# A change to a kernel

A Trainium2 kernel in Tile. Each change is traced through the code before it is run; then its result is given, and at the end why.

## The inputs

From the reference program:

~~~python
D_MODEL = 1024
BATCH = 1
SEQ = 1024
DEPTH = 1
HEAD_DIM = 64
N_HEADS_NA = 8
N_HEADS_DIL = 8
N_HEADS = N_HEADS_NA + N_HEADS_DIL
D_NA = N_HEADS_NA * HEAD_DIM
D_DIL = N_HEADS_DIL * HEAD_DIM
D_MIX = D_NA + D_DIL
D_FF = 2816
GRID_W = 64
NA_KH = 8
NA_KW = 16
NA_COL_BLOCK = 16
NA_COL_SPAN = 32
DIL_PATTERNS = ((128, 1), (512, 4), (2048, 16))
DIL_QBLOCK = 128
T5_BUCKETS = 32
T5_MAX_DIST = 1024
NORM_EPS = 1e-6
MASK_VALUE = -1e30
kernel_name = 'hybrid_na_dilated_macaron_layer'
_drawn_inputs = setup_inputs
def setup_inputs(seed: int = 0) -> dict:
    key = jax.random.key(seed)
    ks = jax.random.split(key, 20)
    def nrm(k, shape, scale):
        return jax.random.normal(k, shape, jnp.float32) * scale
    def gain(k, shape):
        return 1.0 + 0.05 * jax.random.normal(k, shape, jnp.float32)
    return {
        'x': nrm(ks[0], (BATCH, SEQ, D_MODEL), 1.0),
        'ffn1_pre_g': gain(ks[1], (DEPTH, D_MODEL)),
        'ffn1_w_gate': nrm(ks[2], (DEPTH, D_MODEL, D_FF), D_MODEL ** -0.5),
        'ffn1_w_up': nrm(ks[3], (DEPTH, D_MODEL, D_FF), D_MODEL ** -0.5),
        'ffn1_w_down': nrm(ks[4], (DEPTH, D_FF, D_MODEL), D_FF ** -0.5),
        'ffn1_post_g': gain(ks[5], (DEPTH, D_MODEL)),
        'mix_pre_g': gain(ks[6], (DEPTH, D_MODEL)),
        'w_qkv': nrm(ks[7], (DEPTH, D_MODEL, 3 * D_MIX), D_MODEL ** -0.5),
        'na_rel_bias': nrm(ks[8], (DEPTH, N_HEADS_NA, 2 * NA_KH - 1, 2 * NA_KW - 1), 0.5),
        't5_rel_bias': nrm(ks[9], (N_HEADS_DIL, T5_BUCKETS), 0.5),
        'na_out_g': gain(ks[10], (DEPTH, D_NA)),
        'dil_out_g': gain(ks[11], (DEPTH, D_DIL)),
        'w_out': nrm(ks[12], (DEPTH, D_MIX, D_MODEL), D_MIX ** -0.5),
        'mix_post_g': gain(ks[13], (DEPTH, D_MODEL)),
        'ffn2_pre_g': gain(ks[14], (DEPTH, D_MODEL)),
        'ffn2_w_gate': nrm(ks[15], (DEPTH, D_MODEL, D_FF), D_MODEL ** -0.5),
        'ffn2_w_up': nrm(ks[16], (DEPTH, D_MODEL, D_FF), D_MODEL ** -0.5),
        'ffn2_w_down': nrm(ks[17], (DEPTH, D_FF, D_MODEL), D_FF ** -0.5),
        'ffn2_post_g': gain(ks[18], (DEPTH, D_MODEL)),
    }
def setup_inputs(seed=0):
    import zlib
    import numpy as np
    out = dict(_drawn_inputs(seed))
    spreads = {}
    factors = {'ffn2_post_g': 3.675}
    for name, (base, spread) in spreads.items():
        noise = np.random.default_rng([zlib.crc32(name.encode()), seed]).standard_normal(out[name].shape)
        drawn = base * np.exp(spread * noise) if base else spread * noise
        out[name] = jnp.asarray(drawn.astype(out[name].dtype))
    for name, factor in factors.items():
        out[name] = (out[name] * factor).astype(out[name].dtype)
    return out
~~~

## The kernel

This version passes the check below. Parts that the changes do not touch are left out, as marked.

~~~python
from collections import deque
from contextlib import ExitStack
import numpy as np
import concourse.bass as bass
import concourse.tile as tile
from concourse import mybir
from concourse.masks import make_identity
F32 = mybir.dt.float32
F32R = mybir.dt.float32r
I32 = mybir.dt.int32
AF = mybir.ActivationFunctionType
ALU = mybir.AluOpType
PSUM = bass.MemoryType.PSUM
SP, POOL, DVE, ACT = [getattr(mybir.EngineType, e) for e in ("SP", "Pool", "DVE", "Activation")]
SEQ, D, DFF = 1024, 1024, 2816
P, T = 128, 512
KD = D // P
NF, NPAIR = DFF // P, DFF // P // 2
EPS = 1e-6
NEG = -1e30
NP = 4
VW = 130
RW = 132
# ... lines 24 to 26 left out
PASSES = ((A11, B11), (A12, B21), (S2, T2), (S1, T1), (S4, B22), (S3, T3), (A22, T4))
# ... lines 28 to 31 left out
        self.todo = deque()
        self.units, self.fillers = deque(), deque()
        self.left, self.rate, self.debt = 0, 0, 0
        self.steps, self.sums, self.pace = deque(), deque(), 1
# ... lines 36 to 62 left out
    def fill(self, n):
        for _ in range(min(n, len(self.fillers))):
            self.fillers.popleft()()
    def behind(self, f, *engines):
        with ExitStack() as st:
            for e in engines:
                st.enter_context(self.tc.issue_after(next(
                    i for i in reversed(self.nc.cur_bb.bb.instructions) if i.engine == e)))
            f()
class Weights:
    def __init__(self, c, srcs):
        self.c, self.srcs, self.raw, self.ready = c, deque(srcs), deque(), deque()
    def fetch(self):
        if self.srcs:
            raw = self.c.wp.tile([P, 1024], F32, tag="raw", name="wraw", bufs=2)
            self.c.nc.sync.dma_start(raw, self.srcs.popleft())
            self.raw.append(raw)
    def prepare(self):
        c, nc = self.c, self.c.nc
        raw = self.raw.popleft()
        hi, lo = [c.wp.tile([P, 1024], F32R, tag=t, name="w" + t, bufs=4) for t in ("hi", "lo")]
# ... lines 84 to 87 left out
    def next(self, ready=2):
# ... lines 89 to 93 left out
def rstd_turns(c, ss, n, more=None):
    nc, k = c.nc, ss.shape[1]
    h, y, e = [c.small.tile([P, 4], F32, tag=t, name=t)[:, :k] for t in ("v", "y", "e")]
    def begin():
        if more is not None:
            nc.vector.scalar_tensor_tensor(h, ss, 0.5 / n, more, op0=ALU.mult, op1=ALU.add)
        else:
            x = ss
            if len(ss.shape) == 3:
                nc.vector.tensor_add(h, ss[:, :, 0], ss[:, :, 1])
                x = h
            nc.vector.tensor_scalar(h, x, 0.5 / n, 0.5 * EPS, op0=ALU.mult, op1=ALU.add)
        nc.vector.tensor_scalar(y.bitcast(I32), h.bitcast(I32), 1, None, op0=ALU.logical_shift_right)
        nc.vector.tensor_scalar(y.bitcast(I32), y.bitcast(I32), -1.0, float(0x5F3759DF - 2**22 - 2**31),
                                op0=ALU.mult, op1=ALU.add)
# ... lines 109 to 116 left out
def rstd_of(c, ss, n, more=None):
    y, turns = rstd_turns(c, ss, n, more)
# ... lines 119 to 125 left out
def transpose_in(c, x, hi, lo, tag="tr", pool=None):
    nc = c.nc
    ps = (pool or c.pst).tile([P, 4, P], F32, tag=tag, name="trp")
# ... lines 129 to 132 left out
class Operand:
    def __init__(self, c, gain, which):
        self.c, self.gain, self.x, self.parts, self.wait, self.open = c, gain, {}, {}, deque(), 0
# ... lines 136 to 138 left out
    def second(self):
        for b in (S1, S2, S3, S4, A22):
            self.x[b] = [self.c.xb.tile([P, 4, T], F32R, tag=f"x{b}{i}", name=f"x{b}{i}") for i in range(2)]
# ... lines 142 to 144 left out
    def squares(self, ts, xs, junk=None):
        c = self.c
        ss = c.small.tile([P, 4], F32, tag="ss", name="ss")
        xns = [None if junk is not None else c.xp.tile([P, D], F32, tag="xn", name="xn", bufs=c.xn) for _ in ts]
        for i, (x, xn) in enumerate(zip(xs, xns)):
            sumsq(c, x, ss[:, i:i + 1], xn if junk is None else junk)
        return ts, xs, xns, ss
    def scale(self, ts, xs, xns, ss):
        r = rstd_of(self.c, ss[:, :len(ts)], D)
        for i, n in enumerate(zip(ts, xs, xns)):
            self.c.sums.append(lambda i=i, n=n: self.tile(*n, r[:, i:i + 1]))
    def tile(self, t, x, xn, r):
        c, nc = self.c, self.c.nc
        if xn is None:
            xn = c.xp.tile([P, D], F32, tag="xn", name="xn", bufs=c.xn)
        nc.vector.scalar_tensor_tensor(xn, x, r, self.gain, op0=ALU.mult, op1=ALU.mult)
        a1, a2 = xn[:, :T], xn[:, T:]
        if t < 4:
            nc.gpsimd.dma_start(self.saved[t], xn)
            self.parts[t] = deque(((A11, a1), (A12, a2)))
        else:
            self.wait.append((t, a1, a2))
            self.sums()
    def sums(self):
# ... lines 169 to 172 left out
        t, a1, a2 = self.wait.popleft()
        x1 = c.xp.tile([P, D], F32, tag="x1", name="x1", bufs=c.deep)
# ... lines 175 to 178 left out
        add, sub = nc.vector.tensor_add, nc.vector.tensor_sub
# ... lines 180 to 183 left out
    def put(self, t):
        for i in range(5 if t >= 4 else 2):
            self.c.steps.append(lambda: self.one(t))
    def one(self, t):
        while not self.parts.get(t):
            self.c.sums.popleft()()
        b, src = self.parts[t].popleft()
        cols = slice(t % 4 * P, t % 4 * P + P)
# ... lines 192 to 204 left out
def nat_mm(c, acc, x, t, k, ws, start, stop):
    sl, cols = slice(t * P, (t + 1) * P), slice(k % 2 * T, k % 2 * T + T)
    hi, lo = ws[k // 2]
# ... lines 208 to 215 left out
def nat_weights(c, ready=2):
    return [c.w.next(ready) for _ in range(2)]
def nat_fillers(c, x, part, halves):
    for g in halves:
        ws = []
        for t in range(4):
            acc = []
            for k in range(4):
                def filler(g=g, t=t, k=k, ws=ws, acc=acc):
                    ws.extend(() if ws else nat_weights(c, 1))
                    acc.extend(() if acc else [nat_bank(c)])
# ... lines 227 to 229 left out
                c.fillers.append(filler)
    return ws
class RightSums:
    def __init__(self, c, pairs):
        self.c, self.pairs, self.r = c, pairs, {}
    def load(self, i):
        c = self.c
        if i < len(self.pairs):
            r = self.r[i] = c.tj.tile([P, 4, T], F32, tag="r", name="tr")
            l, u = self.pairs[i][0]
            c.nc.sync.dma_start(r[:, 0:4:3, :], l)
            c.nc.sync.dma_start(r[:, 1:3, :], u)
    def steps(self):
        return [lambda: self.load(0)] + [lambda i=i: self.c.behind(lambda: self.sums(i), DVE)
                                                for i in range(len(self.pairs))]
    def sums(self, i):
        nc, r = self.c.nc, self.r.pop(i)
        nc.vector.tensor_sub(r[:, 0:2], r[:, 1:3], r[:, 0:2])
        nc.vector.tensor_sub(r[:, 2], r[:, 2], r[:, 0])
        nc.vector.tensor_sub(r[:, 3], r[:, 3], r[:, 2])
        nc.gpsimd.dma_start(self.pairs[i][1].rearrange("j p x -> p j x"), r)
        self.load(i + 1)
# ... lines 252 to 258 stand in the diff
            r = self.raw[b] = c.wg.tile([P, 4, T], F32, tag="r", name="wraw")
# ... lines 260 to 268 stand in the diff
    def mm(self, ps, w, i, a, go_on=False, cols=slice(0, T)):
        hi, lo = w
        xhi, xlo = self.op.x[a]
        for k in range(4):
            sl = slice(k * P, (k + 1) * P)
            mm3(self.c, ps[:, cols], hi[:, i, sl], lo[:, i, sl], xhi[:, k, cols], xlo[:, k, cols],
                not go_on and k == 0, k == 3, go_on)
            if k % 2:
                self.c.step()
    def bank(self):
        return self.c.psm.tile([P, T], F32, tag="mm", name="mmp")
    def keep(self, ps, tag):
        s = self.c.sp.tile([P, T], F32, tag=tag, name=tag)
        self.c.nc.scalar.copy(s, ps)
        return s
# ... lines 284 to 294 stand in the diff
        self.fetch_left(1)
    def ahead(self, begun=(), ready=None):
        c, nc = self.c, self.c.nc
        late = None
        self.begun = dict(enumerate(begun))
        if 0 not in self.w:
            self.split_left(0)
        for b in range(self.early):
# ... lines 303 to 315 stand in the diff
                s1 = None if b >= len(begun) else a
                if s1 is not None:
                    a = self.bank()
                self.mm(a, w, 1, A12, s1 is None)
                self.sink.first(b, a, True, *(() if s1 is None else (s1,)))
            c.tick()
        if ready:
            c.behind(self.begin, DVE, ACT)
        late()
    def save(self, b, a):
        self.kept[b], s1 = self.c.dr.tile([P, T], F32, name="s1d"), self.keep(a, "s1")
        self.c.nc.gpsimd.dma_start(self.kept[b], s1)
        return s1
    def prepare(self, b):
# ... lines 330 to 332 left out
        r, w = self.raw.pop(b), self.w.setdefault(b, {})
        t2 = self.c.wt.tile([P, 1, T], F32, tag="t", name="traw")
        def direct():
            if b >= self.early:
                w["g"] = self.split(r[:, 0:4:3, :], "g")
# ... lines 338 to 340 left out
        def second():
            w[T2] = self.split(t2, "t", self.c.wt)
        def sums():
            w[T1] = self.split(r[:, 0:2, :], "m")
        def rest():
            w[B22] = self.split(r[:, 2:4, :], "n")
            self.fetch(b + 2)
        return direct, second, sums, rest
    def begin(self):
        direct, second, *self.more = self.prepare(0)
        direct()
        second()
# ... lines 353 to 355 left out
    def run(self, final=None):
        c, nc, sp = self.c, self.c.nc, self.c.sp
        last = None
        for b in range(self.n):
            w, early = self.w.pop(b), b < self.early
            direct, second, sums, rest = self.prepare(b + 1)
# ... lines 362 to 408 left out
class GatePairs:
# ... lines 410 to 413 left out
    def first(self, b, ps, keep, s1=None):
# ... lines 415 to 424 left out
    def tile(self):
        return self.c.cp.tile([P, T], F32, tag="g1", name="sg", bufs=3)
    def second(self, b, ps, u2):
        c, nc = self.c, self.c.nc
        sg = self.sg.pop(b)
        if u2 is None:
            g = sg
            nc.vector.tensor_mul(g, ps, sg)
        else:
            t = c.cp.tile([P, T], F32, tag="t", name="sgt", bufs=1)
            nc.sync.dma_start(t, sg)
            g = self.tile()
            nc.vector.tensor_add(g, ps, u2)
            nc.vector.tensor_mul(g, g, t)
        nc.gpsimd.dma_start(self.g[A12 if b % 2 else A11][b // 2], g)
        self.got[b, 0] = g
    def last(self, b, gate, up):
# ... lines 442 to 448 left out
        a11, a12, a21, a22 = [self.got.pop(k) for k in ((b - 1, 0), (b, 0), (b - 1, 1), (b, 1))]
# ... lines 450 to 456 left out
            nc.gpsimd.dma_start(self.g[k][i], v)
class Passes:
    def __init__(self, c, n, left, right, take, last=None):
        self.c, self.left, self.right, self.take = c, left, right, take
        self.own = not isinstance(left, Operand)
        groups = [list(range(i, min(i + 4, n))) for i in range(0, n, 4)]
        self.groups = [groups] * 6 + [last or groups]
# ... lines 464 to 483 stand in the diff
            nc.vector.tensor_sub(w[side][:, 1, :m], raw[:, :m], w[side][:, 0, :m].bitcast(F32))
        for j, i in enumerate(ids):
            lhs = [w[0][:, h, j, :] for h in range(2)] if self.own else [h[:, i, :] for h in self.left.x[a]]
            self.ready.append((lhs, [w[-1][:, h, j, :] for h in range(2)]))
    def run(self, *which, upto=6):
        c = self.c
        for p in which:
            chained = PASSES[p][0] in CHAINED
# ... lines 492 to 494 left out
            for gi, g in enumerate(groups):
                while self.todo and self.todo[0][0] <= upto and len(self.ready) < len(g) + 3:
                    self.fetch()
                ops = [self.ready.popleft() for _ in g]
                end = gi == len(groups) - 1
                for t in range(4):
# ... lines 501 to 503 left out
                    for j, ((ahi, alo), (bhi, blo)) in enumerate(ops):
# ... lines 505 to 513 left out
def combine(c, halves, rows, wide=False):
    nc = c.nc
    w = 4 * VW if wide else T
    first = c.ha.tile([P, 4, 2, w], F32, tag="ha", name="ha")
    second = c.second = c.hb.tile([P, 4, 2, w], F32, tag="hb", name="hb")
# ... lines 519 to 551 left out
class Finish:
    def __init__(self, c, src, dst, gain, op):
        self.c, self.src, self.dst, self.gain, self.op = c, src, dst, gain, op
# ... lines 555 to 558 left out
    def load(self):
        c = self.c
        self.xt = [c.xp.tile([P, D], F32, tag="xl", name="xl", bufs=4) for _ in range(4)]
        for t in range(4):
            c.nc.sync.dma_start(self.xt[t], self.src[4 + t])
        self.q = c.small.tile([P, 4], F32, tag="q", name="q", bufs=1)
    def end(self, t, h):
# ... lines 566 to 569 left out
        for g, queue in enumerate((nc.sync, nc.scalar)):
            sl = slice(g * T, g * T + T)
            nc.vector.scalar_tensor_tensor(x[:, sl], h[:, sl], r, x[:, sl], op0=ALU.mult, op1=ALU.add)
            queue.dma_start(self.dst[t][:, sl], x[:, sl])
    def scale(self, t0, n):
        r = rstd_of(self.c, self.ss[:, t0:t0 + n], D)
        self.r = {**getattr(self, "r", {}), **{t0 + i: r[:, i:i + 1] for i in range(n)}}
    def rest(self, ts, h):
        c, nc = self.c, self.c.nc
        xs = [c.xp.tile([P, D], F32, tag="x", name="x") for t in ts]
        for t, x in zip(ts, xs):
            nc.gpsimd.dma_start(x, self.src[t])
        def add(t, x):
            nc.vector.scalar_tensor_tensor(x, h(t), self.r[t], x, op0=ALU.mult, op1=ALU.add)
            nc.gpsimd.dma_start(self.dst[t], x)
        c.sums.extend([lambda: None] * 2 + [lambda t=t, x=x: add(t, x) for t, x in zip(ts, xs)])
        if self.op is not None:
            c.sums.append(lambda: self.op.norm(ts, xs))
def bias_consts():
    d = np.arange(-255, 256)
    def bucket(rel):
        n = np.abs(rel)
        large = 8 + (np.log(np.maximum(n, 1) / 8.0) / np.log(128.0) * 8).astype(np.int64)
        large = np.minimum(large, 15)
        return np.where(rel > 0, 16, 0) + np.where(n < 8, n, large)
    onehot = np.zeros((32, 1022), np.float32)
    onehot[bucket(d), np.arange(511)] = 1.0
    onehot[bucket(4 * d), 511 + np.arange(511)] = 1.0
    lncount = np.empty((1, 1022), np.float32)
    lncount[0, :511] = np.where(np.abs(d) <= 64, 0.0, NEG)
    cnt = (np.abs(d) <= 64).astype(np.int64) + (d % 4 == 0)
    lncount[0, 511:] = np.where(cnt > 0, np.log(np.maximum(cnt, 1)), NEG)
    c = np.arange(P) % 8
    e = np.arange(8)
    m = np.zeros((P, 16, 3, 8), np.float32)
# ... lines 605 to 638 stand in the diff
    def first(self, b, ps, keep):
        self.put(b, 0, 0, ps)
    def second(self, b, ps, u2):
        c = self.c
        k = c.cp.tile([P, T], F32, tag="g1", name="k")
        c.nc.vector.tensor_add(k, ps, u2)
        self.put(b, 1, 0, k)
    def last(self, b, q, k):
        self.put(b, 0, 1, q)
        self.put(b, 1, 1, k)
    def put(self, b, kind, h, x):
        c, nc = self.c, self.c.nc
        p = QK_ORDER[b]
        e = c.sp.tile([P, 2, T], F32R, tag="qk", name="qk", bufs=c.qkbufs)
        strip = kind == 0 and p < NP
        parts = [e[:, 0], e[:, 1]]
        if kind and p >= NP:
            x = x.rearrange("p (t c) -> p c t", c=4)
            parts = [e[:, j].rearrange("p (c t) -> p c t", c=4) for j in range(2)]
        if kind == 0:
            sc = e[:, 1].bitcast(F32)
            if strip:
                nc.scalar.activation(sc.rearrange("p (s r c) -> p r s c", r=8, s=8),
                                     x.rearrange("p (r s c) -> p r s c", r=8, s=8), AF.Copy, scale=0.125)
            else:
                nc.scalar.activation(sc, x, AF.Copy, scale=0.125)
            x = sc
        nc.scalar.copy(parts[0], x)
        nc.vector.tensor_sub(parts[1], x, parts[0].bitcast(F32))
        d = c.qk[p][kind]
        if not strip and not (kind and p >= NP):
            nc.gpsimd.dma_start(d[:, :, h * T:(h + 1) * T], e.bitcast(F32))
            return
        for j in range(2):
            if strip:
                dst = d[:, j].rearrange("p (s r c) -> p s (r c)", s=8, r=16)[:, :, h * 64:h * 64 + 64]
                nc.gpsimd.dma_start(dst, e[:, j].bitcast(F32).rearrange("p (s x) -> p s x", s=8))
            else:
                dst = d[:, j].rearrange("p (c h t) -> p h c t", c=4, h=2)[:, h]
                nc.gpsimd.dma_start(dst, parts[j].bitcast(F32))
# ... lines 679 to 701 left out
        for _, _, _, neg, ex, out in self.rows:
# ... lines 703 to 712 left out
def dil_values(c, pool, p, n):
# ... lines 714 to 716 left out
    v, at = c.v[1], c.v[1].offset + (p - NP) * VW
# ... lines 718 to 730 left out
class DilPair:
# ... lines 732 to 752 left out
    def unit(self, hd, st, q, g, part, quad, un, po):
# ... lines 754 to 756 left out
        first = quad * 4 + un * 2
        def scores():
# ... lines 759 to 762 left out
            for j in range(2):
# ... lines 764 to 771 left out
                else:
# ... lines 773 to 775 left out
                    x0 = k0 - blk * P + 128
# ... lines 777 to 782 left out
                neg = self.ob[:, blk, VW + hd:VW + hd + 1] if part else self.sa[:, blk, hd:hd + 1]
                u.rows.append((out, bias, sj, neg, ex, pj))
        def outs():
            if un == 0:
                po.append(c.pso.tile([P, 4, 65], F32, tag="o", name="po"))
# ... lines 788 to 811 left out
    def merge(self):
# ... lines 813 to 816 left out
        na, nb = sa, obn[:, :, VW:RW]
# ... lines 818 to 826 left out
        def sums():
# ... lines 828 to 847 left out
def put_values(c, g, t, x):
    for i in range(2):
        if g:
            dst = c.v[1].rearrange("(m c i) f -> m i c f", c=4, i=16)[2 * t + i]
        else:
            dst = c.v[0].rearrange("(s r c) f -> r s c f", s=8, r=16)[2 * t + i]
        c.nc.gpsimd.dma_start(dst, x[i * 64:i * 64 + 64])
def na_bias(c, p, hd):
    nb = c.gp.tile([P, 2, 384], F32, tag="g", name="nb")
# ... lines 857 to 866 left out
def na_unit(c, p, hd, s, og, vs, st, nb, stt, po, done):
# ... lines 868 to 871 left out
    def scores():
        ps = c.pss.tile([P, 512], F32, tag="s", name="sp")
        pv = ps[:, :n * P].rearrange("p (r e) -> p r e", r=16)
# ... lines 875 to 884 left out
    def outs():
        if i4 == 0:
            po.append(c.pso.tile([P, 4, 65], F32, tag="o", name="po"))
# ... lines 888 to 901 left out
class GroupNorm:
    def __init__(self, c, og, b0, gain, strip, ot):
        self.c, self.og, self.b0, self.gain, self.strip, self.ot = c, og, b0, gain, strip, ot
    def squares(self, cols, part=0):
# ... lines 906 to 914 left out
        self.r, turns = rstd_turns(self.c, self.ss if parts == 2 else self.ss[:, :, 0], 512)
        return turns
    def scale(self):
        def one(i):
            o = self.og[:, self.b0 + i, :]
            self.c.nc.vector.scalar_tensor_tensor(o, o, self.r[:, i:i + 1], self.gain, op0=ALU.mult, op1=ALU.mult)
        return [lambda i=i: one(i) for i in range(4)]
    def put(self, i):
        c, nc, b, ot = self.c, self.c.nc, self.b0 + i, self.ot
        o = self.og[:, b, :]
        if not self.strip:
            hi, lo = [ot[b // 4][:, j, :, b % 4 * P:b % 4 * P + P] for j in range(2)]
            transpose_in(c, o, hi, lo)
            return
        ps = c.pst.tile([P, 4, P], F32, tag="tr", name="trp")
        for j in range(4):
            nc.tensor.transpose(ps[:, j, :], o[:, j * P:(j + 1) * P], c.ident)
        for hf in range(2):
            src = ps[:, :, hf * 64:hf * 64 + 64].rearrange("p k (r c) -> p k r c", r=8)
            hi, lo = [ot[hf][:, j].rearrange("p k (r s c) -> p k r s c", r=8, s=8)[:, :, :, b, :] for j in range(2)]
            nc.scalar.copy(hi, src)
            nc.vector.tensor_sub(lo, src, hi.bitcast(F32))
def layer(tc, a, out):
    nc = tc.nc
    c = Ctx(tc)
    with ExitStack() as ctx:
        def pool(name, bufs, stack=ctx, **kw):
            return stack.enter_context(tc.tile_pool(name=name, bufs=bufs, reuse_waits="tile", **kw))
        def sub():
            return ctx.enter_context(ExitStack())
# ... lines 945 to 947 left out
        def ordered(*more):
            return tc.manual_schedule(engines={mybir.EngineType.PE, *more})
        c.dr = pool("dr", 1, space=bass.MemoryType.DRAM)
# ... lines 951 to 954 left out
        c.gab = [c.dr.tile([8, P, 640], F32, name=f"gab{i}") for i in range(2)]
        c.nb = c.dr.tile([8, P, 16, 24], F32, name="nb")
        c.qk = [[c.dr.tile([P, 2, SEQ], F32, name=f"qk{p}_{k}") for k in range(2)] for p in range(8)]
        c.v = [c.dr.tile([SEQ, 4 * VW], F32, name=f"v{g}") for g in range(2)]
        c.ob = [c.dr.tile([SEQ, RW], F32, name=f"ob{g}") for g in range(4)]
        x1 = [c.dr.tile([P, D], F32, name=f"x1_{t}") for t in range(8)]
        x2 = [c.dr.tile([P, D], F32, name=f"x2_{t}") for t in range(8)]
        x0 = [a["x"][t * P:(t + 1) * P, :] for t in range(8)]
        o = [out[t * P:(t + 1) * P, :] for t in range(8)]
        ts1, tsv, ts2 = [[c.dr.tile([4, P, T], F32, name=f"ts{w}_{i}") for i in range(n)]
                         for w, n in (("1", NPAIR), ("v", 4), ("2", NPAIR))]
        def right(w, ts, where):
            def get(i):
                q = {k: ts[i][j] for j, k in enumerate((T1, T3, T2, T4))}
                for (g, u), k in zip(((0, 0), (0, 1), (1, 1)), (B11, B21, B22)):
                    ch = where(i)[u]
                    q[k] = w[g, ch // 2][:, ch % 2 * T:ch % 2 * T + T]
                return q
            return get
        get1, get2 = [right(w, ts, lambda i: (2 * i, 2 * i + 1)) for w, ts in ((a["wd1"], ts1), (a["wd2"], ts2))]
        getv = right(a["wv"], tsv, lambda i: (i, i + 4))
        def down_sums(w, ts):
            return RightSums(c, [([w[g, i].rearrange("p (j x) -> p j x", j=2) for g in range(2)], ts[i])
                                 for i in range(NPAIR)]).steps()
        def value_sums(w, ts):
            return RightSums(c, [([w[g, i // 2:i // 2 + 3:2, :, i % 2 * T:i % 2 * T + T].rearrange("j p x -> p j x")
                                   for g in range(2)], ts[i]) for i in range(4)]).steps()
        def plan(n, at):
            c.flush()
# ... lines 984 to 991 stand in the diff
        def prep_pool(stack, gains, xn=2, deep=1):
            c.deep = deep
# ... lines 994 to 1006 stand in the diff
            e = sub()
            early_pools(e)
            if begin:
                left_pool(e)
                pg.start()
            begun = begin(pg) if begin else ()
            plan(pg.early, turns)
            r = sub()
            def ready(prep=prep):
                c.flush()
                prep.close()
                c.wg, c.tj, c.wt = [pool(n, b, r, side="right") for n, b in (("wg", 2), ("tj", 1), ("wt", 1))]
                pg.fetch(0)
                pg.fetch(1)
            pg.ahead(begun, ready)
# ... lines 1022 to 1031 stand in the diff
                                 [[0, 1], [2, 3], [4, 5, 6, 7, 8, 9, 10]] if pre is None else None))
                q = pool("praw", 4, r, side="right")
                w0 = c.hb.tile([P, 2, 2, 2, T], F32R, tag="hb", name="pw0")
                w1 = [c.xa.tile([P, 4, T], F32R, tag=f"x{A11}{i}", name="pw1").rearrange("p (h m) x -> p h m x", h=2)
                      for i in range(2)]
                for w2 in ([w0[:, i] for i in range(2)], w1):
                    ps[0].fetch(w2, [q.tile([P, 2, T], F32, tag="x", name="praw") for _ in range(2)])
                r.close()
            pg.run(final)
            w.close()
            prep, ps = prep2, ps[0]
            c.xp = pool("post", 1, w)
            m = sub()
            c.pw, c.pr, c.ha, c.tj = pool("pw", 5, w), pool("pr", 4, w), pool("ha", 1, w), pool("tj", 1, m)
            fin = Finish(c, src, dst, load_gain(c, post, "post"), None)
            hs = {}
            def rows(t, h):
                hs[t] = h.rearrange("p a b -> p (a b)")
                if pre is None and t >= 4:
                    fin.end(t, hs[t])
            ps.take = combine(c, fin.half, rows)
            spread(more, 36)
            c.todo[7] = lambda f=c.todo[7]: (f(), c.behind(
                lambda: nc.scalar.activation(fin.gain, fin.gain, AF.Copy, scale=0.5), ACT))
            ps.run(0, 1, 2, 3, 4)
            c.flush()
            m.close()
            if pre is None:
                prep_pool(prep, [])
                plan(24, {0: [lambda: fin.scale(0, 4), lambda: fin.rest([0, 1], hs.get)],
                          6: [lambda: fin.rest([2, 3], hs.get)], 12: [fin.load]})
            else:
                gain, = prep_pool(prep, [(pre, "pre")])
# ... lines 1065 to 1071 stand in the diff
            return op, fin, hs, prep
        heads = [(p, hd) for p in QK_ORDER for hd in range(2)]
        pairs, loaded = {}, deque()
        def load_head():
            if not heads:
                return
            p, hd = heads.pop(0)
            third = p >= NP and (2 * (p - NP) + hd) % 3 == 2
            st = load_stack(c, p, hd, c.op if third else c.stk)
# ... lines 1081 to 1083 left out
            loaded.append((pairs[p], st, g))
        def next_head():
            if len(loaded) < 2 + (len(heads) > 9):
                load_head()
            return loaded.popleft()
        def queued(f):
            c.behind(f, SP, POOL)
        s1, s2, xas = sub(), sub(), sub()
        gemm_psum(s1)
        c.xa = pool("xa", 1, xas, side="right")
        prep = sub()
        with ExitStack() as order:
            order.enter_context(ordered(DVE, ACT))
            c.deep, c.xn = 2, 3
            c.xp = pool("xp", 2, prep, side="right")
            def load(ts, queues):
                for t, q in zip(ts, queues):
                    xs[t] = c.xp.tile([P, D], F32, tag="x", name="x", bufs=4)
                    q.dma_start(xs[t], x0[t])
            xs = {}
            load((0, 1), (nc.sync, nc.scalar))
            op0 = Operand(c, load_gain(c, a["ffn1_pre_g"], "pre"), 0)
            def begin(pg):
                load((2, 3), (nc.scalar, nc.sync))
                def drain():
                    while c.sums:
                        c.sums.popleft()()
                def norm(*ts):
                    op0.scale(*n[ts])
# ... lines 1113 to 1117 left out
                pg.split_left(0)
# ... lines 1119 to 1121 left out
                pg.split_left(1)
                acc, s1 = [pg.bank() for _ in range(2)], []
                for b in range(2):
                    pg.mm(acc[b], pg.w[b], 0, A11, cols=slice(0, 256))
# ... lines 1126 to 1129 left out
                for b in range(2):
                    pg.mm(acc[b], pg.w[b], 0, A11, cols=slice(256, 512))
                    s1.append(pg.save(b, acc[b]))
                    if b:
                        op0.one(1)
                load((4, 5), (nc.gpsimd, nc.gpsimd))
                op0.one(2)
                op0.one(3)
                order.close()
                order.enter_context(ordered())
# ... lines 1140 to 1171 stand in the diff
            c.flush()
            e.close()
            prep.close()
# ... lines 1175 to 1181 stand in the diff
            vp.take = combine(c, lambda t, g, h: None, vrows, True)
            nc.sync.dma_start(c.second[:, :, 0], vs1.rearrange("t p x -> p t x"))
# ... lines 1184 to 1190 stand in the diff
            vp.run(6)
            e.close()
            c.sp, c.cp, c.qkbufs = pool("sp", 2, w), pool("cp", 2, w), 3
            for n in ("stk", "gp"):
                setattr(c, n, pool(n, 2, s2, side="right"))
            c.vp = pool("vp", 1, s2, side="right")
            def first_bias():
                by_residue(nc.gpsimd.tensor_copy, loaded[0][2][:, 0], loaded[0][2][:, 2])
            plan(8, {5: [lambda: queued(load_head)], 7: [lambda: queued(load_head), lambda: queued(first_bias)]})
            pg.run()
            w.close()
            qkv.close()
            s1.close()
        dil, na = [[[a["wo"][g, i] for i in ii] for g in range(2)] for ii in ((0, 1), (2, 3))]
        c.w = Weights(c, dil[1] + dil[0] + na[1] + na[0] + dil[1] + na[1])
        s7, s3, s4, s5 = sub(), sub(), sub(), sub()
        ogp = pool("og", 1, s3, side="right")
        og = c.og = [ogp.tile([P, 8, 512], F32, name=f"og{g}") for g in range(2)]
        for n, b in (("at", 2), ("pp", 4), ("ptp", 3)):
            setattr(c, n, pool(n, b, s4, side="right"))
        for n, b, st in (("pst", 2, s7), ("pss", 2, s5), ("pso", 2, s5), ("psm", 2, s5)):
            setattr(c, n, pool(n, b, st, space=PSUM))
        gd = c.at.tile([P, D], F32, tag="gd", name="gd", bufs=1)
        nc.sync.dma_start(gd[:, 0:512], a["na_out_g"].broadcast_to([P, 512]))
        nc.sync.dma_start(gd[:, 512:D], a["dil_out_g"].broadcast_to([P, 512]))
        c.cmask = c.at.tile([P, 384], F32, tag="cmask", name="cmask", bufs=1)
# ... lines 1217 to 1220 left out
        def attended():
            ops.close()
# ... lines 1223 to 1228 left out
            def begin():
                xo["ws"] = nat_fillers(c, ot[0], xo["part"], (1, 0))
                c.rate = (len(c.fillers) - 3) / c.left
# ... lines 1232 to 1239 left out
        early = [GroupNorm(c, og[0], 4 * quad, gd[:, :512], True, None) for quad in range(2)]
# ... lines 1241 to 1249 left out
        with ordered(DVE, ACT):
# ... lines 1251 to 1270 left out
            for p in range(NP):
                for hd in range(2):
                    vs, st, nb = next_head()
# ... lines 1274 to 1286 left out
            turns, scales = early[1].root(), early[1].scale()
            for i, put in enumerate(puts):
                first = turns[2 * i:2 * i + 2] if i < 2 else scales[i - 2:i - 1]
# ... lines 1290 to 1302 left out
        with ordered():
# ... lines 1304 to 1307 left out
            prep = sub()
# ... lines 1309 to 1312 left out
            pg = gate_pairs(3, op, a["wg2"], a["wu2"], 10)
            fin = Finish(c, x1, x2, p2, op)
            hs = [part, hs1p.tile([P, 4, D], F32, name="hs")]
            A = lambda *ts: lambda: fin.rest(ts, lambda t: hs[t // 4][:, t % 4, :])
            U = lambda t: lambda: op.put(t)
            def sink(h, t, g, ps):
                cols = slice(g * T, (g + 1) * T)
# ... lines 1320 to 1387 left out
~~~

## The check

Each version is built for the chip and then run in the instruction-level simulator with its race detector on. The run must end, and the outputs must be finite and agree with the reference within bounds. A version can fail by a data race, a semaphore race, a deadlock, NaN or inf, wrong values, a read of memory that it has not written, or a refusal by the build. The simulator fills memory that was never written with NaN and refuses most reads of bytes that still belong to an earlier tile. Tile gives a tile its slot at its first write; tiles of one tag take their slots in the order in which the code first writes them, while other ready work may be reordered; a deadlock over slots is found when the kernel is built.

## Change 1, to the kernel above

~~~diff
--- before.py
+++ after.py
@@ -252,7 +252,7 @@
 class PairGemm:
     def __init__(self, c, op, srcs, early, sink):
         self.c, self.op, self.srcs, self.early, self.sink = c, op, srcs, early, sink
-        self.n, self.raw, self.w, self.kept = len(srcs), {}, {}, {}
+        self.n, self.raw, self.w, self.kept, self.place, self.raws = len(srcs), {}, {}, {}, None, None
     def fetch(self, b):
         c, nc = self.c, self.c.nc
         if b < self.n:
@@ -260,9 +260,10 @@
             left, up = [s.rearrange("p (i x) -> p i x", i=2) for s in self.srcs[b]]
             nc.sync.dma_start(r[:, 0:4:3, :], left)
             nc.sync.dma_start(r[:, 1:3, :], up)
-    def split(self, raw, tag, pool=None):
+    def split(self, raw, tag, pool=None, place=None):
         c, nc = self.c, self.c.nc
-        hi, lo = [(pool or c.wr).tile(list(raw.shape), F32R, tag=tag + p, name="w" + p) for p in ("hi", "lo")]
+        hi, lo = place() if place else [(pool or c.wr).tile(list(raw.shape), F32R, tag=tag + p, name="w" + p)
+                                        for p in ("hi", "lo")]
         nc.scalar.copy(hi, raw)
         nc.vector.tensor_sub(lo, raw, hi.bitcast(F32))
         return hi, lo
@@ -284,11 +285,11 @@
     def fetch_left(self, b):
         if b < min(self.early, self.n):
             c = self.c
-            self.raw[b] = c.wg.tile([P, 2, T], F32, tag="g", name="graw")
+            self.raw[b] = (self.raws or c.wg).tile([P, 2, T], F32, tag="raw" if self.raws else "g", name="graw")
             c.nc.sync.dma_start(self.raw[b], self.srcs[b][0].rearrange("p (i x) -> p i x", i=2))
     def split_left(self, b):
         if b < self.early:
-            self.w[b] = self.split(self.raw.pop(b), "g")
+            self.w[b] = self.split(self.raw.pop(b), "g", None, None if b % 3 else self.place)
             self.fetch_left(b + 2)
     def start(self):
         self.fetch_left(0)
@@ -303,13 +304,16 @@
             if ready and b == self.early - 1:
                 ready()
             w = self.w.pop(b)
-            if b + 1 not in self.w:
+            later = self.place and b == 1
+            if b + 1 not in self.w and not later:
                 self.split_left(b + 1)
             a = self.begun.pop(b, None)
             if a is None:
                 a = self.bank()
                 self.mm(a, w, 0, A11)
                 self.save(b, a)
+            if later:
+                c.behind(lambda: self.split_left(b + 1), ACT, DVE)
             if late:
                 late()
             def late(b=b, a=a, w=w):
@@ -464,20 +468,32 @@
         if self.own:
             self.groups[0] = [groups[0][:2], groups[0][2:]] + groups[1:]
         self.todo = deque((p, g[j:j + 2]) for p in range(7) for g in self.groups[p] for j in range(0, len(g), 2))
-        self.ready = deque()
+        self.ready, self.places, self.loaded, self.raws = deque(), deque(), deque(), None
+    def load(self, raw):
+        p, ids = self.todo[len(self.loaded)]
+        for j, i in enumerate(ids):
+            self.c.nc.sync.dma_start(raw[:, j], self.right(i)[PASSES[p][1]])
+        self.loaded.append(raw)
     def fetch(self, w=None, raws=()):
         c, nc = self.c, self.c.nc
-        p, ids = self.todo.popleft()
+        p, ids = self.todo[0]
         a, b = PASSES[p]
         m, raws = len(ids), deque(raws)
+        if self.places:
+            w = [self.places.popleft()()]
+            if not self.loaded:
+                self.load(self.raws.tile([P, 2, T], F32, tag="raw", name="praw"))
+        self.todo.popleft()
         if w is None:
             w = c.pr.tile([P, 1 + self.own, 2, 2, T], F32R, tag="w", name="pw")
             w = [w[:, side] for side in range(1 + self.own)]
         for side in range(1 + self.own):
-            raw = raws.popleft() if raws else c.pw.tile([P, 2, T], F32, tag="raw", name="praw")
+            loaded = bool(self.loaded)
+            raw = (self.loaded or raws).popleft() if self.loaded or raws else c.pw.tile([P, 2, T], F32, tag="raw",
+                                                                                       name="praw")
             if side < self.own:
                 nc.sync.dma_start(raw[:, :m], self.left[a][ids[0]:ids[0] + m].rearrange("i p x -> p i x"))
-            else:
+            elif not loaded:
                 for j, i in enumerate(ids):
                     nc.sync.dma_start(raw[:, j], self.right(i)[b])
             nc.scalar.copy(w[side][:, 0, :m], raw[:, :m])
@@ -605,34 +621,52 @@
     m[:, :, 0] = np.where(e[None] >= c[:, None], 0.0, NEG)[:, None]
     m[:, :, 2] = np.where(e[None] < c[:, None], 0.0, NEG)[:, None]
     return onehot, lncount, m.reshape(P, 384)
-def build_bias(c, rel, t5, onehot, lncount):
-    nc = c.nc
+def bias_steps(c, rel, t5, onehot, lncount, bp):
+    nc, g = c.nc, c.nc.gpsimd
     stk = c.dr.tile([8, 8, 15, 24], F32, name="stk")
     tab = c.dr.tile([2, 8, T], F32, name="tab")
-    t5t = c.bp.tile([32, 8], F32, tag="b0", name="t5t")
-    nc.gpsimd.dma_start(t5t, t5.rearrange("h b -> b h"))
-    for i in range(2):
-        oh = c.bp.tile([P, T], F32, tag="oh", name="oh")
+    kept = {}
+    def load(i):
+        kept["oh"], kept["lc"] = [c.bp.tile([P, T], F32, tag=t, name=t) for t in ("oh", "lc")]
         cols = slice(511 * i, 511 * i + 511)
-        nc.gpsimd.dma_start(oh[:32, :511], onehot[:, cols])
-        lc = c.bp.tile([P, T], F32, tag="lc", name="lc")
-        nc.gpsimd.dma_start(lc[:8, :511], lncount[:, cols].broadcast_to([8, 511]))
+        g.dma_start(kept["oh"][:32, :511], onehot[:, cols])
+        g.dma_start(kept["lc"][:8, :511], lncount[:, cols].broadcast_to([8, 511]))
+    def begin():
+        c.bp = bp()
+        kept["t5"] = c.bp.tile([32, 8], F32, tag="t5", name="t5t")
+        g.dma_start(kept["t5"], t5.rearrange("h b -> b h"))
+        kept["neg"] = c.bp.tile([P, 384], F32, tag="neg", name="neg")
+        g.memset(kept["neg"], NEG)
+        load(0)
+    def table(i):
+        oh, lc = kept["oh"], kept["lc"]
         ps = c.pst.tile([P, 4, P], F32, tag="tr", name="tabp").rearrange("p a b -> p (a b)")
-        nc.tensor.matmul(ps[:8, :511], t5t, oh[:32, :511], start=True, stop=True)
+        nc.tensor.matmul(ps[:8, :511], kept["t5"], oh[:32, :511], start=True, stop=True)
         nc.vector.tensor_add(lc[:8, :511], ps[:8, :511], lc[:8, :511])
-        nc.gpsimd.dma_start(tab[i, :, :511], lc[:8, :511])
-        g = c.gab[i]
-        dst = bass.AP(tensor=g.tensor, offset=g.offset, ap=[[P * 640, 8], [641, P], [1, 511]])
-        nc.gpsimd.dma_start(dst, tab[i, :, :511].unsqueeze(1).broadcast_to([8, P, 511]))
-    neg = c.bp.tile([P, T], F32, tag="oh", name="neg")
-    nc.gpsimd.memset(neg[:, :384], NEG)
-    nc.gpsimd.dma_start(c.nb.rearrange("h p r e -> p h (r e)"), neg[:, :384].unsqueeze(1).broadcast_to([P, 8, 384]))
-    for cc in range(8):
-        nc.gpsimd.dma_start(stk[cc], rel[:, :, 7 - cc:31 - cc])
-    for r in range(16):
+        g.dma_start(tab[i, :, :511], lc[:8, :511])
+        if i == 0:
+            load(1)
+    def shift(h):
+        for i in range(2):
+            x = c.gab[i]
+            dst = bass.AP(tensor=x.tensor, offset=x.offset + h * P * 640, ap=[[641, P], [1, 511]])
+            g.dma_start(dst, tab[i, h:h + 1, :511].broadcast_to([P, 511]))
+    def fill(h):
+        g.dma_start(c.nb[h:h + 2].rearrange("h p r e -> p h (r e)"),
+                    kept["neg"].unsqueeze(1).broadcast_to([P, 2, 384]))
+    def shifted(cc):
+        g.dma_start(stk[cc], rel[:, :, 7 - cc:31 - cc])
+    def rows(r):
         r0 = min(max(r - 4, 0), 8)
-        nc.gpsimd.dma_start(c.nb[:, r * 8:r * 8 + 8, r0:r0 + 8, :].rearrange("h c r e -> c h (r e)"),
-                            stk[:, :, r0 - r + 7:r0 - r + 15, :].rearrange("c h r e -> c h (r e)"))
+        g.dma_start(c.nb[:, r * 8:r * 8 + 8, r0:r0 + 8, :].rearrange("h c r e -> c h (r e)"),
+                    stk[:, :, r0 - r + 7:r0 - r + 15, :].rearrange("c h r e -> c h (r e)"))
+    at = {0: [begin], 1: [lambda: table(0)], 2: [lambda: table(1)]}
+    for n in range(8):
+        for first, f in ((1, shifted), (4, shift), (10, lambda n: rows(2 * n)), (10, lambda n: rows(2 * n + 1))):
+            at.setdefault(first + n, []).append(lambda f=f, n=n: f(n))
+    for n in range(4):
+        at[n + 3].append(lambda n=n: fill(2 * n))
+    return {k: [lambda f=f: c.behind(f, POOL, DVE) for f in fs] for k, fs in at.items()}
 class QKPairs:
     def __init__(self, c):
         self.c = c
@@ -984,8 +1018,8 @@
             def turn(fs):
                 return lambda: [f() for f in fs]
             c.todo.extend(turn(at.get(i, ())) for i in range(n))
-        def one_a_turn(steps, n, first):
-            plan(n, {first + i: [f] for i, f in enumerate(steps)})
+        def one_a_turn(steps, n, first, more):
+            plan(n, {i: steps[i - first:i - first + 1] * (i >= first) + more.get(i, []) for i in range(n)})
         def spread(steps, n, skip=0):
             m, n = len(steps), n - skip
             plan(n + skip, {skip + k: steps[m * k // n:m * (k + 1) // n] for k in range(n)})
@@ -994,13 +1028,14 @@
             c.xp = pool("xp", 2, stack, side="right")
             c.xn = xn
             return [load_gain(c, *g) for g in gains]
-        def early_pools(stack, n=3):
-            c.wr, c.sp = pool("wr", 3, stack), pool("sp", n, stack)
+        def early_pools(stack, n=3, wr=3):
+            c.wr, c.sp = pool("wr", wr, stack), pool("sp", n, stack)
         def left_pool(stack, **kw):
             c.wg = pool("wg", 2, stack, **kw)
         def gate_pairs(which, op, wg, wu, early):
             return PairGemm(c, op, [(wg[f], wu[f]) for f in range(NF)], early, GatePairs(c, which))
-        def ffn(which, op, prep, pg, get, turns, sums, more, post, pre, src, dst, begin=None):
+        def ffn(which, op, prep, pg, get, turns, sums, more, post, pre, src, dst, begin=None,
+                tables=lambda *x: {}, tail=lambda *x: {}):
             w = sub()
             c.xb = pool("xb", 1, w)
             op.second()
@@ -1022,10 +1057,12 @@
             e.close()
             c.wr, c.cp, c.sp = pool("wr", 1, w), pool("cp", 2, w), pool("sp", 2, w)
             pg.begin_rest()
-            one_a_turn(sums, NF, NF - 3 - len(sums))
+            bt = sub()
+            one_a_turn(sums, NF, NF - 3 - len(sums), tables(pool, bt))
             prep2, ps = sub(), []
             def final():
                 c.flush()
+                bt.close()
                 r.close()
                 c.hb = pool("hb", 1, prep2, side="right")
                 ps.append(Passes(c, NPAIR, pg.sink.g, get, None,
@@ -1065,7 +1102,7 @@
                 op = fin.op = Operand(c, gain, which)
                 U = lambda t: lambda: op.put(t)
                 plan(24, {0: [lambda: fin.scale(0, 4), lambda: fin.rest([0, 1], hs.get)], 8: [U(0)],
-                          9: [lambda: fin.rest([2, 3], hs.get)], 10: [U(1)], 17: [U(2)], 19: [U(3)]})
+                          9: [lambda: fin.rest([2, 3], hs.get)], 10: [U(1)], 17: [U(2)], 19: [U(3)], **tail(prep, op)})
             ps.run(5, 6)
             c.flush()
             w.close()
@@ -1140,32 +1177,50 @@
                 return s1
             F = lambda *ts: lambda: op0.norm(ts, [xs[t] for t in ts])
             L, U = (lambda *ts: lambda: load(ts, [nc.gpsimd] * 2)), (lambda t: lambda: op0.put(t))
-            op, fin, hs, prep = ffn(1, op0, prep, gate_pairs(1, op0, a["wg1"], a["wu1"], 9), get1,
-                                    {0: [F(4, 5), L(6, 7)], 2: [U(4)], 3: [F(6, 7), U(5)], 5: [U(6)], 6: [U(7)]},
-                                    down_sums(a["wd1"], ts1), value_sums(a["wv"], tsv),
-                                    a["ffn1_post_g"], a["mix_pre_g"], x0, x1, begin)
-            qkv, w, e = sub(), sub(), sub()
-            c.xb = pool("xb", 1, qkv)
-            op.second()
             vs1 = c.dr.tile([4, P, 4 * VW], F32, name="vs1")
-            c.pr, c.pw, c.vt = pool("pr", 3, e), pool("pw", 2, e), pool("vt", 2, e)
-            U = lambda t: lambda: op.put(t)
-            A = lambda *ts: lambda: fin.rest(ts, hs.get)
+            vp, vts, early = [], [], []
             def vearly(p, t, ps):
-                v = c.vt.tile([P, 4 * VW], F32, tag="v", name="vt")
-                nc.gpsimd.memset(v.rearrange("p (h f) -> p h f", f=65)[:, :, 64:65], 1.0)
+                v = vts[(p + t + 3 * p) % 4]
                 nc.scalar.copy(by_head(v), ps.rearrange("p (h f) -> p h f", f=64))
                 if p == 0:
                     nc.gpsimd.dma_start(vs1[t], v)
                 else:
                     put_values(c, 0, t, v)
-            vp = Passes(c, 4, op, getv, vearly)
-            left_pool(prep, side="right")
+            def values_ahead(stack, op):
+                vp.append(Passes(c, 4, op, getv, vearly))
+                raws, first = pool("pv", 2, stack, side="right"), pool("pf", 1, stack, side="right")
+                def place():
+                    return first.tile([P, 1, 2, 2, T], F32R, tag="w", name="pw")[:, 0]
+                def load():
+                    vp[0].raws = raws
+                    vp[0].places.append(place)
+                    early.extend((place, raws))
+                    for i in range(2):
+                        vp[0].load(raws.tile([P, 2, T], F32, tag="raw", name="praw"))
+                return {13: [load], 20: [lambda: vp[0].fetch()]}
+            op, fin, hs, prep = ffn(1, op0, prep, gate_pairs(1, op0, a["wg1"], a["wu1"], 9), get1,
+                                    {0: [F(4, 5), L(6, 7)], 2: [U(4)], 3: [F(6, 7), U(5)], 5: [U(6)], 6: [U(7)]},
+                                    down_sums(a["wd1"], ts1), value_sums(a["wv"], tsv),
+                                    a["ffn1_post_g"], a["mix_pre_g"], x0, x1, begin,
+                                    lambda pool, e: bias_steps(c, a["na_rel_bias"], a["t5_rel_bias"], a["onehot"],
+                                                               a["lncount"], lambda: pool("bp", 1, e)), values_ahead)
+            qkv, w, e = sub(), sub(), sub()
+            c.xb = pool("xb", 1, qkv)
+            op.second()
+            vp, = vp
+            pr, c.vt = pool("pr", 2, e), pool("vt", 1, e)
+            vp.places.extend([lambda: pr.tile([P, 1, 2, 2, T], F32R, tag="w", name="pw")[:, 0]] * 3)
+            for i in range(4):
+                vts.append(c.vt.tile([P, 4 * VW], F32, tag=f"v{i}", name="vt"))
+                nc.gpsimd.memset(vts[i].rearrange("p (h f) -> p h f", f=65)[:, :, 64:65], 1.0)
+            U = lambda t: lambda: op.put(t)
+            A = lambda *ts: lambda: fin.rest(ts, hs.get)
             pg = PairGemm(c, op, [(a["wqk"][p], a["wqk"][8 + p]) for p in QK_ORDER], 8, QKPairs(c))
-            plan(8, {0: [lambda: fin.scale(4, 4), A(4, 5)], 4: [U(4)], 5: [lambda: queued(pg.start)]})
+            pg.place, pg.raws = (lambda: [early[0]()[:, i] for i in range(2)]), early[1]
+            plan(8, {0: [lambda: fin.scale(4, 4), A(4, 5)], 4: [U(4), lambda: queued(pg.start)], 7: [lambda: pg.split_left(0)]})
             vp.run(0, 1, upto=1)
             e.close()
-            early_pools(e, 2)
+            early_pools(e, 2, 2)
             c.qkbufs = 2
             plan(8, {0: [A(6, 7), U(5)], 3: [U(6)], 5: [U(7)]})
             pg.ahead()
@@ -1175,7 +1230,6 @@
             xas.close()
             c.wr, c.wt, c.wg = pool("wr", 1, w), pool("wt", 1, w), pool("wg", 2, w)
             c.pr, c.pw, c.ha, c.hb = pool("pr", 3, e), pool("pw", 3, e), pool("va", 1, e), pool("vb", 1, e)
-            c.bp = pool("bp", 2, e)
             def vrows(t, h):
                 for g in range(t < 4, 2):
                     put_values(c, g, t, h[:, g])
@@ -1184,7 +1238,6 @@
             vp.run(2, 3)
             pg.fetch(0)
             pg.fetch(1)
-            build_bias(c, a["na_rel_bias"], a["t5_rel_bias"], a["onehot"], a["lncount"])
             vp.run(4, 5)
             pg.begin()
             pg.begin_rest()
~~~

### Trace

1. Hunks in order.
- `PairGemm.__init__`: adds `place` and `raws`, both None.
- `split`: optional `place()` supplies `hi, lo` in place of pool `wr`.
- `fetch_left`, `split_left`: raw tile from `self.raws` with tag `raw`; blocks with `b % 3 == 0` use `self.place`.
- `ahead`: with `place` set, block 2 is split after block 1's first matmuls.
- `Passes`: `places`, `loaded`, `raws`, `load`, and a changed `fetch`.
- `build_bias` becomes `bias_steps`, one step per turn; pool `bp` has bufs 1 and tags `oh`, `lc`, `t5`, `neg`.
- `one_a_turn` merges `more`; `early_pools` takes `wr`; `ffn` gains `tables`, `tail` and stack `bt`.
- Caller: pools `pv` (2), `pf` (1), `pr` (2), `vt` (1, four tags); `pg.place` and `pg.raws` are set, and the old `bp` and `build_bias` call are removed.

2. Defaults. For the gate GEMMs `self.place` is None. `None if b % 3 else self.place` is then None for every b, and `later = self.place and b == 1` is None. `fetch_left` keeps `c.wg` with tag `g`. Those two GEMMs are unchanged.

3. `Passes.load` and `fetch` for `vp`. n = 4 gives one group `[0,1,2,3]`, and `own` is False because `left` is an `Operand`. `todo` starts (0,[0,1]), (0,[2,3]), (1,[0,1]), (1,[2,3]). At turn 13 `load` runs twice, with `len(self.loaded)` 0 and then 1, so the raws hold pass 0's two pairs. At turn 20 `fetch` takes `place` from `pf`, finds `loaded` non-empty, pops entry 0 of `todo` and raw 0.
   In `vp.run(0, 1, upto=1)` the condition `len(self.ready) < len(g) + 3` is `< 7`. `ready` is 2 and goes 4, 6, 8. Fetch 2 uses loaded raw 1. Fetches 3 and 4 find `loaded` empty and load `todo[0]` before the popleft, which is the right entry. Places: 1 from `pf` plus 3 from `pr`, for 4 fetches. The counts agree.

4. Could `pr` with bufs 2 block the third `pr` tile? It waits for the first `pr` tile, pass 0's ids [2,3]. PE reads that tile in pass 0, from a fetch already issued. The third tile is first read in pass 1, so PE does not need it before it has finished pass 0. This closes.

5. Value tiles. `(p + t + 3 * p) % 4` equals `(4p + t) % 4`, so it is t for t = 0..3. Each of `v0`..`v3` is written in pass 0, sent to `vs1[t]`, then overwritten in pass 1. These are the same tile objects, so the write-after-read on the DMA is tracked. The ones columns come from the four memsets, traced before `vp.run`. `by_head(v)` is defined in left-out lines; the old code also put the memset before that copy, so the copy leaves column 64 alone.

6. `bias_steps`. `begin` at turn 0 opens `bp`, writes `t5` and `neg`, and loads `oh`, `lc`. `table(0)` at turn 1 uses them and then `load(1)` takes new tiles of the same tags. The new `oh` waits for the matmul and the new `lc` waits for the DMA to `tab[0]`; both are earlier and depend on nothing later. `table(1)` is at turn 2.
   `shifted` runs at 1..8, `fill` at 3..6, `shift` at 4..11, `rows` at 10..17. Every `rows` follows `shifted(7)` at 8 and `fill(6)` at 6. NF = 22 turns hold key 17. `final` flushes before `bt.close()`.
   Shape of `shift`: destination [128, 511], source `tab[i, h:h+1, :511]` broadcast to [128, 511]. Per-head offset `h * P * 640` matches `gab` [8, P, 640]. It closes.

7. `one_a_turn`: for i < first the slice is multiplied by False and is empty; for i ≥ first it is one step. The keys of `tail`, 13 and 20, do not clash with 0, 8, 9, 10, 17, 19. For ffn2 both defaults return an empty dict.

8. Raw tiles shared by `vp` and `pg`. Tag `raw` in `pv` has 2 slots: value raws 0..3, then `graw` 0 and 1 from `pg.start` at turn 4. All four value raws are created before the first matmul of the run (step 3), and their readers are the ACT copy and DVE subtraction of those fetches. The slots free without `pg`.

9. The placed split. The lines are:
   `pg.place, pg.raws = (lambda: [early[0]()[:, i] for i in range(2)]), early[1]`
   and `early[0]` is `place`, which does
   `return first.tile([P, 1, 2, 2, T], F32R, tag="w", name="pw")[:, 0]`.
   How many tiles does one `pg.place()` make? `early[0]()` stands inside the comprehension, so it is called for i = 0 and again for i = 1. Tile W1 gives `hi = W1[:, 0]` and a second tile W2 gives `lo = W2[:, 1]`. Both have tag `w` in pool `pf`, opened as `pool("pf", 1, ...)`, so there is one slot.

10. Run by hand for b = 0, at turn 7 through `pg.split_left(0)`. The shapes fit: `hi`, `lo` and the raw are all [P, 2, T].
   - `nc.scalar.copy(hi, raw)`: first write of W1. The slot was held by W0, the value operand of the turn-20 fetch. W0 is released once pass 0's matmuls on ids [0,1] end, so W1 gets the slot.
   - `nc.vector.tensor_sub(lo, raw, hi.bitcast(F32))`: first write of W2, and also a read of W1. W2 needs the only slot of tag `w`. That slot belongs to W1 until all of W1's accessors are done, and this same subtraction is one of them.
   The instruction therefore waits for a release that depends on itself.

11. Could W1 be released early, because its last reader comes before? It is read again later: `self.w[0] = (hi, lo)`, and `ahead` calls `self.mm(a, w, 0, A11)` and, from the late part, `self.mm(a, w, 1, A12, ...)`, each reading `hi[:, i, sl]`. These calls also read `lo`, so they too finish after the subtraction. No reordering puts all of W1's reads before W2's first write.

12. Does another path avoid this place? `split_left(0)` passes `None if b % 3 else self.place`; with b = 0 that is `self.place`. `pg.place` is set before `plan(8, ...)`, and 0 < `self.early` = 8. The path is taken unconditionally, and again for b = 3 and b = 6.

13. Remaining places. With `later`, block 2 (b % 3 = 2) uses `wr` with bufs 2, after block 0's late reads have been traced by the end of turn b = 1 or shortly before its use; nothing there precedes the fault. Space: `pv` is 2 × 4 KiB, `pf` 8 KiB, `pr` 2 × 8 KiB, and `vt` 4 × 2080 bytes against 2 × 2080 before. The old `pr` was 3 × 8 KiB and `pw` 2 × 4 KiB. The total of live pools cannot be formed, since several are in left-out lines. The operands remain SBUF for ACT and DVE, and the GpSimd memsets write SBUF only.

14. Weighing. The value prefetch, bias steps and shared raws close on their counts. The self-dependency over the single `w` slot of `pf` is certain on every schedule. It should show when slots are allotted, before any simulation. A space refusal is a lesser possibility. The forecast is a deadlock over slots, found at the build, at the `tensor_sub` of the QK GEMM's block 0.

Verdict before the run: it deadlocks (chance of passing: 3 in 100).

### Result

The version deadlocked.

~~~text
DeadlockException: Deadlock detected!
Tile pw_5656 (needed by I-5658, InstTensorTensor from kernel.py::268) is waiting for a slot of tag 'w' of pool 'pf' (bufs=1); all of that tag's slots are held by pw_5655.
Tile xn_5786 (needed by I-5788, InstActivation from kernel.py::125) is waiting for a slot of tag 'xn' (without tag= or offset=, a tile's tag is its name) of pool 'xp' (bufs=2); all of that tag's slots are held by xn_5517, xn_5785.
Tile x1_5973 (needed by I-5974, InstDMACopy from kernel.py::175) is waiting for a slot of tag 'x1' (without tag= or offset=, a tile's tag is its name) of pool 'xp' (bufs=1); all of that tag's slots are held by x1_5828.
Tile graw_5676 (needed by I-5677, InstDMACopy from kernel.py::289) is waiting for a slot of tag 'raw' of pool 'pv' (bufs=2); all of that tag's slots are held by graw_5563, graw_5659.
If the tiles on a line above must be live at the same time, raise bufs= for their tag or give some of them another tag.
  line 1437, in kernel: with tile.TileContext(nc) as tc:
~~~

## Trying a fix

Step 9 found this fault: `early[0]()` inside the comprehension makes two tiles of tag `w`. In the message, pw_5655 holds the only slot of `pf`, and pw_5656 is the tile that I-5658 writes. A repair can take `hi` and `lo` from one tile; a second slot would waste half of each tile.

~~~diff
--- before.py
+++ after.py
@@ -1217,5 +1217,5 @@
             A = lambda *ts: lambda: fin.rest(ts, hs.get)
             pg = PairGemm(c, op, [(a["wqk"][p], a["wqk"][8 + p]) for p in QK_ORDER], 8, QKPairs(c))
-            pg.place, pg.raws = (lambda: [early[0]()[:, i] for i in range(2)]), early[1]
+            pg.place, pg.raws = (lambda: [x[:, i] for x in [early[0]()] for i in range(2)]), early[1]
             plan(8, {0: [lambda: fin.scale(4, 4), A(4, 5)], 4: [U(4), lambda: queued(pg.start)], 7: [lambda: pg.split_left(0)]})
             vp.run(0, 1, upto=1)
~~~

One call now gives one tile, whose halves are `hi` and `lo`, so the subtraction needs no second slot. Block 3's tile waits for block 0's late matmuls, which are traced at b = 1, before `split_left(3)`; block 6 follows block 3 likewise. The `graw`, `xn` and `x1` waits are likely consequences of the first. No space is added. A second fault in the new prefetch or value tiles could still show, but their counts close. Chance of passing: 84 in 100.

The patched version passed the check.

The run confirms that the one-line patch cures the fault for the check, and the `xn`, `x1` and `graw` waits went with it, as the forecast thought likely. The space total fits too. The shared `raw` tiles and the early fetch stay, so nothing of the change is given up. The patched version was not run on a chip.

## Why change 1 failed

The rule comes from the section on the check: a tile gets its slot at its first write, and with every slot of its tag held it waits for a release. Before the change `split` took `hi` and `lo` from `wr` under two tags, `tag + p`, so the subtraction that reads the one and writes the other never met a shared slot.

On a chip. The build stops while the instructions are being ordered, so no program exists and nothing reaches a chip.

The trace in hindsight. Steps 9 to 11 decided it: two calls, one slot, and a subtraction that reads the slot's holder.

Four statements are false. Step 7 says that for i ≥ first the slice is one step. `first` is `NF - 3 - len(sums)`, which is 22 - 3 - 12 = 7, so the slice is empty again in turns 19 to 21; this is harmless. Step 13 says block 2 is split "after block 0's late reads have been traced". In the turn b = 1, `if later:` and its `self.split_left(b + 1)` stand before `if late:` and `late()`, so block 0's late reads are traced after that split. Its claim that block 2 uses `wr` holds. Step 13 also says that the operands of ACT and DVE remain SBUF, but in `table` the `tensor_add` reads `ps`, a matmul output in PSUM; the old `build_bias` did the same, so this is harmless. Step 1 says that `bias_steps` has one step per turn, but turn 4 holds `shifted(3)`, `shift(0)` and `fill(2)`; step 6 places them rightly.

Recounted and right: the fetches (`ready` 2, 4, 6, 8), four places for four fetches, `(4p + t) % 4` equal to t, bias steps ending at turn 17, and the sizes listed. The patched version settles the open doubt on space. Step 5 rested partly on the left-out `by_head`.

To carry over. When a change lets a callback supply both outputs of a hi/lo split, count how often one use calls the tile constructor and compare that with `bufs` of its tag. Two tiles that one instruction reads and writes cannot share a single slot.
